# Hybrid transformer block with recurrence, attention, gating and feed-forward layer

A Trainium2 kernel in Tile, and a series of changes to it. Each change is traced through the code, then its result is given.

The kernel takes 512 tokens of width 1024 through recurrent, attention and gating branches, a merge, and a feed-forward layer with 22 feature rows of 128. Most float32 matmul operands are split into a `hi` part (ScalarE copy) and a `lo` part (VectorE subtraction), and TensorE adds three products into PSUM. Most weights outside `pairs` follow `wlist`: `unit()` hands out one entry and `wload` prepares up to two entries beyond it, mostly in rings of three "hi" and three "lo" tiles. The down projection forms most of its result from seven block products, `products(1)` to `products(7)`: `fo_sum` combines feature blocks a11, a12, a21 and a22, in place except for `s1`, `prep` splits the operands, and accumulating DMAs combine the weight blocks. SBUF tiles share slots by tag, and the framework derives semaphores and slot waits from the order in which the code reads and writes each tile.

## The inputs

The reference program's inputs, by name, type and shape:

~~~text
x: float32 [1, 512, 1024]
g_pre_mix: float32 [1, 1024]
g_post_mix: float32 [1, 1024]
g_pre_ffn: float32 [1, 1024]
g_post_ffn: float32 [1, 1024]
w_in: float32 [1, 1024, 9776]
gmlp_ln_g: float32 [1, 1024]
gmlp_ln_b: float32 [1, 1024]
gmlp_ws: float32 [1, 4, 128, 128]
gmlp_bs: float32 [1, 4, 128]
nsa_pe_k: float32 [1, 32, 64]
nsa_pe_v: float32 [1, 32, 64]
nsa_wk1: float32 [1, 2048, 256]
nsa_wk2: float32 [1, 256, 64]
nsa_wv1: float32 [1, 2048, 256]
nsa_wv2: float32 [1, 256, 64]
rnn_conv_w: float32 [1, 4, 1024]
rnn_conv_b: float32 [1, 1024]
rnn_wa: float32 [1, 16, 64, 64]
rnn_ba: float32 [1, 1024]
rnn_wx: float32 [1, 16, 64, 64]
rnn_bx: float32 [1, 1024]
rnn_lam: float32 [1, 1024]
w_br_a: float32 [1, 1024, 1024]
w_br_b: float32 [1, 1024, 1024]
w_br_c: float32 [1, 1024, 1024]
w_o: float32 [1, 1024, 1024]
w_ffn_in: float32 [1, 1024, 5632]
w_ffn_out: float32 [1, 2816, 1024]
~~~

## The kernel

This version passes the check below. Parts that the changes do not touch are left out, as marked.

~~~python
from contextlib import ExitStack, nullcontext
import concourse.bass as bass
import concourse.tile as tile
from concourse import mybir
from concourse._compat import with_exitstack
import concourse._compat as _compat
def _quiet(msg, *args, **kwargs):
    pass
_compat.warn_once_per_call_stack = _quiet
_compat.log.warn_once_per_call_stack = _quiet
try:
    import concourse.bass as _b
    _b.log.warn_once_per_call_stack = _quiet
except Exception:
    pass
F32 = mybir.dt.float32
F32R = mybir.dt.float32r
I32 = mybir.dt.int32
AF = mybir.ActivationFunctionType
OP = mybir.AluOpType
PSUM = bass.MemoryType.PSUM
S = 512
D = 1024
NK = 8
G = 4
NCMP = 31
NFF = 22
EPS = 1e-6
GELU_K = 0.044715
GELU_C = 0.7978845608028654
V_PRE, V_POST, V_PREF, V_POSTF, V_LNG, V_LNB = 0, 8, 16, 24, 32, 40
V_CW, V_CB, V_BA, V_BX, V_LAM = 48, 80, 88, 96, 104
NVEC = 112
T_XR, T_U, T_CMP, T_QKV, T_MG = 0, 16, 24, 28, 40
OUT_SHAPE = (S, D)
@with_exitstack
def hybrid_block(ctx: ExitStack, tc: tile.TileContext, A, out):
    nc = tc.nc
    V, SC, GP, PE, SY = nc.vector, nc.scalar, nc.gpsimd, nc.tensor, nc.sync
    const = ctx.enter_context(tc.tile_pool(name="const", bufs=1))
    mid = ctx.enter_context(tc.tile_pool(name="mid", bufs=1))
    stage = ctx.enter_context(tc.tile_pool(name="stage", bufs=2))
    merge = ctx.enter_context(tc.tile_pool(name="merge", bufs=1))
    wts = ctx.enter_context(tc.tile_pool(name="wts", bufs=2))
    big = ctx.enter_context(tc.tile_pool(name="big", bufs=1))
    early = tc.tile_pool(name="early", bufs=1)
    shared = early.__enter__()
    phase = [None]
    TAGS = {"h": 4, "y": 4, "m": 2}
    PHASES = ({"slab": 3, "wab": 2, "vt": 2, "xc": 1}, {"q": 2, "k": 1, "v": 1, "P": 2, "yb": 2, "mask": 1}, {"mo": 4, "x": 2, "gb": 1, "f": 1, "w2": 1})
    BANKS = [{"mm": 6, "tr": 2}, {"mm": 3, "sc": 2, "tr": 2, "o": 1}, {"mm": 6, "tr": 2}]
    psum = [None, None, None]
    def next_banks(i):
        if psum[0]:
            psum[0].__exit__(None, None, None)
        psum[0] = tc.tile_pool(name=f"psum{i}", bufs=1, space=PSUM, reuse_waits="tile")
        psum[1:] = psum[0].__enter__(), BANKS[i]
    def next_phase(i):
        if phase[0]:
            phase[0].__exit__(None, None, None)
        if i == 2:
            early.__exit__(None, None, None)
        phase[0] = tc.tile_pool(name=f"phase{i}", bufs=1, reuse_waits="tile")
        pool = phase[0].__enter__()
        for t in PHASES[i]:
            phase_pool[t] = (pool, PHASES[i][t])
    phase_pool = {}
    cnt = [0]
    def nm(s):
        cnt[0] += 1
        return f"{s}_{cnt[0]}"
    def slab(name, dt=F32, tag="slab", shape=(4, S)):
        pool, bufs = (merge if tag == "m" else big, TAGS[tag]) if tag in TAGS else phase_pool[tag]
        return pool.tile([128, *shape], dt, tag=tag, name=nm(name), bufs=bufs)
    def row(name, dt=F32, tag="row"):
        return mid.tile([128, S], dt, tag=tag, name=nm(name), bufs={"row": 6, "q32": 2, "tg": 2}[tag])
    def bank(tag):
        return psum[1].tile([128, S], F32, tag=tag, name=nm(tag), bufs=psum[2][tag])
    class Pair:
        def __init__(self, name, dt=F32, tag="slab"):
            self.t = [slab(name, dt, tag) for _ in range(2)]
        def __getitem__(self, k):
            return self.t[k // 4][:, k % 4, :]
    def f32(ap):
        return ap.bitcast(F32)
    def split(src, hi, lo, lo_eng=None):
        res["hi"] = SC.activation(hi, src, AF.Copy)
        e = lo_eng or V
        if e is GP:
            GP.tensor_sub(lo, src, f32(hi))
        else:
            res["lo"] = V.tensor_sub(lo, src, f32(hi))
    res = {}
    wlist = []
    def w_in(*tiles):
        wlist.extend((A["w_in"][t], None) for t in tiles)
    wlist += [(A["w_v"][i], None) for i in range(8)]
    w_in(T_CMP, *range(T_XR, T_XR + 8, 2))
    wlist.append((A["w_gate"], "gate"))
    w_in(*range(T_XR + 1, T_XR + 8, 2), T_CMP + 1, *range(T_XR + 8, T_XR + 16, 2), *range(T_XR + 9, T_XR + 16, 2),
         T_CMP + 2, T_CMP + 3)
    w_in(T_MG + 16, T_MG + 17)
    for j in range(8):
        wlist.append((A["w_br"][2, j], None))
        if j < 6:
            w_in(T_MG + 18 + j)
    w_in(*range(T_U, T_U + 8), *range(T_QKV, T_QKV + 3))
    wlist += [(A["w_vp"][0, i], None) for i in range(2)]
    FILL = (3, 2, 3, 8)
    fill = []
    for j in range(8):
        fill += [(A["w_in"][T_MG + j], None), (A["w_br"][0, j], None)]
    for g in range(G):
        wlist += fill[:FILL[g]]
        fill = fill[FILL[g]:]
        if g < G - 1:
            w_in(*range(T_QKV + 3 * g + 3, T_QKV + 3 * g + 6))
        if g == 1:
            wlist += [(A["w_vp"][1, i], None) for i in range(2)]
    w_in(T_MG + 8, T_MG + 9)
    for j in range(8):
        wlist.append((A["w_br"][1, j], None))
        if j < 6:
            w_in(T_MG + 10 + j)
    wlist += [(A["w_o"][k], t) for k, t in enumerate(["h"] * 4 + ["f"] + ["m"] * 2 + [None])]
    HEAD, LASTV = 2, 2
    wlist += [(A["w_fi"][i], "h" if i < 4 else None) for i in range(2 * HEAD)]
    W0 = len(wlist) - 2 * HEAD
    wlimit = [len(wlist)]
    NQ, NP = 4, NFF // 2
    NS = 2 * NQ
    fo = {}
    for n in (1, 2, 5, 3, 6, 7, 4):
        if n in (6, 7, 4):
            wlist.append((A["w_fo"][NP + NS + (6, 7, 4).index(n)], None))
        wlist += [((n, q), None) for q in range(NQ)]
    wlist += [(A["w_fo"][i], None) for i in range(NS, NP)]
    wready = {}
    wnext = [0]
    wfirst = []
    def wload(upto):
        while wnext[0] < min(upto, wlimit[0]):
            i = wnext[0]
            ap, tag = wlist[i]
            if isinstance(ap, tuple):
                hi = wts.tile([128, 1024], F32R, tag="hi", name=nm("hi"), bufs=3)
                lo = wts.tile([128, 1024], F32R, tag="lo", name=nm("lo"), bufs=3)
                fo["prep"](*ap, hi, lo)
                wready[i] = (hi, lo)
                wnext[0] += 1
                continue
            raw = stage.tile([128, 1024], F32, tag="raw", name=nm("raw"), bufs=2)
            parts = [slice(0, 512), slice(512, 1024)] if i == 0 else [slice(0, 1024)]
            for n, p in enumerate(parts):
                (SC if i == n == 0 else SY).dma_start(raw[:, p], ap[:, p])
                if i == 0:
                    x_in(n + 1)
            if tag == "gate":
                hi = lo = wts.tile([128, 1024], F32R, tag="hi", name=nm("hi"), bufs=3)
                SC.activation(hi, raw, AF.Copy)
                r, h = (t.rearrange("p (k m) -> p k m", m=128)[:, :, 64:] for t in (raw, hi))
                V.tensor_sub(h, r, f32(h))
                wready[i] = (hi, lo)
                wnext[0] += 1
                continue
            if tag:
                u = slab("u", F32R, tag, (2, 1024))
                hi, lo = u[:, 0], u[:, 1]
            else:
                hi = wts.tile([128, 1024], F32R, tag="hi", name=nm("hi"), bufs=3)
                lo = wts.tile([128, 1024], F32R, tag="lo", name=nm("lo"), bufs=3)
            todo = [(raw[:, p], hi[:, p], lo[:, p], V) for p in parts]
            if i == 0:
                wfirst.extend(todo)
            else:
                split(*todo[0])
            wready[i] = (hi, lo)
            wnext[0] += 1
    wcur = [0]
    def unit():
        i = wcur[0]
        wcur[0] += 1
        wload(i + 3)
        return wready.pop(i)
    def passes(ps, hi, lo, xh, xl, m=128, n0=0, n1=S):
        t = 0
        for k in range(NK):
            for w, x in ((hi, xh), (hi, xl), (lo, xh)):
                res["mm"] = PE.matmul(ps[:m, n0:n1], w[:, k * 128:k * 128 + m], x[k][:, n0:n1], start=(t == 0),
                          stop=(t == 3 * NK - 1))
                t += 1
                if t % 6 == 0 and t < 3 * NK:
                    yield
    def matrix(ps, xh, xl, m=128):
        hi, lo = unit()
        yield from passes(ps, hi, lo, xh, xl, m)
    next_phase(0)
    next_banks(0)
    def const0(shape, name):
        return phase_pool["slab"][0].tile(shape, F32, name=name, bufs=1)
    xt = Pair("xt", tag="m")
    def x_in(k):
        SY.dma_start(xt[k], A["xT"][:, k, :])
    x_in(0)
    vec = const0([128, NVEC], "vec")
    SY.dma_start(vec, A["vec"])
    wload(1)
    ones = const0([128, 128], "ones")
    V.memset(ones, 1.0)
    warm = const.tile([128, 1], F32, name="warm")
    V.memset(warm, 0.0)
    SC.activation(warm, warm, AF.Exp)
    ident = const.tile([128, 128], F32, name="ident")
    GP.memset(ident, 0.0)
    GP.affine_select(ident, ident, pattern=[[-1, 128]], compare_op=OP.not_equal, fill=1.0,
                     base=0, channel_multiplier=1)
    cmask = shared.tile([128, 4, 32], F32, name="cmask")
    GP.memset(cmask, 0.0)
    GP.affine_select(cmask, cmask, pattern=[[128, 4], [-16, 32]], compare_op=OP.is_ge,
                     fill=-1e30, base=-31, channel_multiplier=1)
    V.memset(cmask[:, :, 31:32], -1e30)
    seen = const.tile([128, 1], F32, name="seen")
    GP.memset(seen, 1.0)
    GP.affine_select(seen, seen, pattern=[[0, 1]], compare_op=OP.is_ge, fill=0.0, base=-31,
                     channel_multiplier=1)
    def rsqrt(dst, src, n, scale, eps):
        a = const.tile([128, 8], F32, tag="rs_a", name=nm("rs_a"), bufs=2)[:, :n]
        ib = const.tile([128, 8], I32, tag="rs_i", name=nm("rs_i"), bufs=2)[:, :n]
        t = const.tile([128, 8], F32, tag="rs_t", name=nm("rs_t"), bufs=2)[:, :n]
        V.tensor_scalar(a, src, scale, eps, op0=OP.mult, op1=OP.add)
        V.tensor_scalar(ib, a.bitcast(I32), 1, None, op0=OP.logical_shift_right)
        V.tensor_scalar(dst.bitcast(I32), ib, -1.0, float(0x5F3759DF), op0=OP.mult, op1=OP.add)
        for _ in range(3):
            V.tensor_mul(t, dst, dst)
            V.scalar_tensor_tensor(t, t, -0.5, a, op0=OP.mult, op1=OP.mult)
            V.scalar_tensor_tensor(dst, t, 1.5, dst, op0=OP.add, op1=OP.mult)
    def rsqrt2(dst, src, n, under=None):
        a = const.tile([128, 8], F32, tag="rs_a", name=nm("rs_a"), bufs=2)[:, :n]
        t = const.tile([128, 8], F32, tag="rs_t", name=nm("rs_t"), bufs=2)
# ... lines 240 to 250 left out
    def spread(ps, col):
        for c in range(4):
            PE.matmul(ps[:, c * 128:(c + 1) * 128], col[:, c:c + 1].to_broadcast([128, 128]), ident,
                      start=True, stop=True)
# ... lines 255 to 259 left out
    def scaled(k):
        g = vec[:, V_PRE + k:V_PRE + k + 1]
        SC.activation(gh[k], xt[k], AF.Copy, scale=g)
        V.scalar_tensor_tensor(gl[k], xt[k], g, f32(gh[k]), op0=OP.mult, op1=OP.subtract)
# ... lines 264 to 279 left out
    ssx = const.tile([128, 4], F32, name="ssx")
    rstd = const.tile([128, 4], F32, name="rstd")
    rmul = const.tile([128, 3, 4], F32, name="rmul")
# ... lines 283 to 337 left out
    def gelu2(x, dst, c=None):
        s = row("gs")
        SC.activation(s, x, AF.Square, scale=GELU_K ** 0.5 if c is None else rmul[:, 0, c:c + 1])
        V.scalar_tensor_tensor(s, s, 1.0, x, op0=OP.add, op1=OP.mult)
        SC.activation(s, s, AF.Tanh, scale=GELU_C if c is None else rmul[:, 1, c:c + 1])
        V.scalar_tensor_tensor(dst, s, 1.0, x, op0=OP.add, op1=OP.mult)
    wab = {}
    def load_wab():
        raw = slab("wabr", shape=(2, NK, 128))
        SY.dma_start(raw, A["wab"])
        hi = slab("wabh", F32R, "wab", (2, NK, 128))
        lo = slab("wabl", F32R, "wab", (2, NK, 128))
        wab["hi"], wab["lo"] = hi, lo
        for _ in range(4):
            yield
        for k in range(0, NK, 2):
            split(raw[:, :, k:k + 2], hi[:, :, k:k + 2], lo[:, :, k:k + 2])
            yield
# ... lines 356 to 364 left out
        def cw(w):
            return vec[:, V_CW + 8 * w + k:V_CW + 8 * w + k + 1]
# ... lines 367 to 404 left out
    def rg_tile(b, c):
        ps = bank("mm")
        yield from matrix(ps, hh, hl)
        gelu2(ps, rec[b]["GG"][:, c, :])
        rec[b]["gelu"] = c + 1
    def rec_out(b):
        yc["h", b], yc["l", b] = slab("ych", F32R, "y"), slab("ycl", F32R, "y")
        for c in range(4):
            while rec[b].get("gelu", 0) <= c:
                yield
            y = row("yc32")
            V.tensor_mul(y, rec[b]["TI"][:, c, :], rec[b]["GG"][:, c, :])
            split(y, yc["h", b][:, c, :], yc["l", b][:, c, :])
            yield
# ... lines 419 to 437 left out
        def product(c, i, kk, t, hi, lo):
            k = 2 * i + kk
            x, w = ((gh, hi), (gl, hi), (gh, lo))[t]
            res["mm"] = PE.matmul(b[c], x[k][:, c * 128:(c + 1) * 128], w[:, kk * 512:kk * 512 + 512],
                                  start=(k == 0 and t == 0), stop=(k == NK - 1 and t == 2))
# ... lines 443 to 464 left out
    def v_norm():
        st = const0([128, 4, 2, 6], "bnst")
        ag = const.tile([128, 4, 2], F32, name="bnag")
        sd = const.tile([128, 2, 4], F32, name="bnsd")
# ... lines 469 to 483 left out
    def u_tile(j):
# ... lines 485 to 496 left out
        cb = shared.tile([128, 1, 128], F32, tag="cb", name=nm("cb"), bufs=2)
# ... lines 498 to 507 left out
    gates = shared.tile([128, 4, 64], F32, name="gates")
    kcb = shared.tile([128, G, 64], F32, name="kcb")
    vch = shared.tile([128, S], F32R, name="vch")
    vcl = shared.tile([128, S], F32R, name="vcl")
# ... lines 512 to 532 left out
    def cmp_tile(i):
# ... lines 534 to 537 left out
        X = comp[kv]
# ... lines 539 to 551 left out
    def compress(kv):
# ... lines 553 to 559 left out
        X = [slab("x1", shape=(G, 8, 32)), comp[kv]]
# ... lines 561 to 614 left out
    def q_tile(g, p):
        if p == 0:
            at[g] = dict(q=slab("q", F32R, "q"), q32=[None, None])
        Q = at[g]["q"]
# ... lines 619 to 629 left out
    def k_tile(g):
        K = slab("K", F32R, "k", (2, 2, S))
        at[g]["k"] = K
        ps = bank("mm")
        yield from matrix(ps, hh, hl)
        for br in range(2):
            src = ps[64 * br:64 * br + 64]
            for h in range(2):
                SC.activation(K[64 * h:64 * h + 64, 0, br, :], src, AF.Copy)
            for h in range(2):
                V.tensor_sub(K[64 * h:64 * h + 64, 1, br, :], src, f32(K[64 * br:64 * br + 64, 0, br, :]))
        yield
    def v_pair(n):
        us = [unit() for _ in range(2)]
        bs = [bank("mm") for _ in range(2)]
        for c in range(4):
# ... lines 646 to 654 left out
            if c == 1:
                while n == 1 and 1 not in done:
                    yield
                VV = slab("V", F32R, "v", (4, 2, 2, 2, 64))
# ... lines 659 to 665 left out
    def cmp_attn(g):
# ... lines 667 to 674 left out
        P = row("pc").rearrange("p (a h n) -> p a h n", a=4, h=4)
        P3 = P.rearrange("p a h n -> p (a h) n")
        st = mid.tile([128, 2, 4, 4], F32, tag="pcst", name=nm("pcst"), bufs=2)
# ... lines 678 to 694 left out
        PT = [row("pct", F32R) for _ in range(2)]
# ... lines 696 to 707 left out
    class Unit:
        po = {}
        def __init__(self, g, a, brs):
            self.g, self.a, self.brs, self.n = g, a, brs, 128 * (a + 1)
            self.blocks = [(br, kt) for br in brs for kt in range(a + 1)]
            self.pt = {}
        def part(self, j, br):
            o = self.brs.index(br) * self.n
            return self.T[:, j, o:o + self.n]
        def scores(self, j):
            g, a, n, brs = self.g, self.a, self.n, self.brs
            w = len(brs)
            if j == 0:
                self.T = slab("P", tag="P")
                self.st = mid.tile([128, 3, 4, w], F32, tag="ast", name=nm("ast"), bufs=3)
# ... lines 723 to 746 left out
        def turn(self, br, kt):
            pt = bank("tr")
            for j in range(4):
                PE.transpose(pt[:, j * 128:(j + 1) * 128], self.part(j, br)[:, kt * 128:(kt + 1) * 128], ident)
            ph, pl = row("ph", F32R), row("pl", F32R)
            split(pt, ph, pl)
            self.pt[br, kt] = ph, pl
# ... lines 754 to 769 left out
    def mask_in():
        mask[0] = slab("mask", tag="mask", shape=(S,))
        GP.memset(mask[0], 0.0)
        GP.affine_select(mask[0][:, 384:], mask[0][:, 384:], pattern=[[-1, 128]], compare_op=OP.is_ge,
                         fill=-1e30, base=0, channel_multiplier=1)
    def attention(fills):
        slot = [0]
        LAG_T, LAG_V, LAG_C, LAG_K = 3, 3, 4, 3
        def steps(g, slots):
            units = [Unit(g, 0, (0, 1)), Unit(g, 1, (0, 1))] + [Unit(g, a, (br,)) for a in range(2, 4) for br in range(2)]
            SQ = [(n, j) for n in range(len(units)) for j in range(4)]
            TQ = [(n, b) for n, u in enumerate(units) for b in u.blocks]
            VQ = list(TQ)
# ... lines 783 to 818 left out
        def cmp_step():
            wait[0] += 1
            if wait[0] % LAG_C == 0:
                next(nxt[0], None)
        def compressed(g):
            yield from cmp_attn(g)
            cmp_done.add(g)
# ... lines 826 to 851 left out
    def yb_split(tile, k0, k1):
        if k0 == 0:
            yb["h"], yb["l"] = Pair("ybh", F32R, "y"), Pair("ybl", F32R, "y")
        ks = list(range(k0, k1))
        for w in tile:
            if ks:
                k = ks.pop(0)
                split(yb["y"][k], yb["h"][k], yb["l"][k])
            yield w
        for k in ks:
            split(yb["y"][k], yb["h"][k], yb["l"][k])
    mg = {}
    def gate_part(b, j):
        ps = bank("mm")
        yield from matrix(ps, hh, hl)
        t = row("tg", tag="tg")
        mg[b, j] = t
        res["tanh"] = SC.activation(t, ps, AF.Tanh, scale=0.5)
# ... lines 870 to 885 left out
    def rows_in():
        gb = slab("gb", tag="gb", shape=(2, D))
        res["gb"] = gb
        SC.dma_start(gb[:, 0], bass.AP(tensor=A["grow"].tensor, offset=A["grow"].offset, ap=[[0, 128], [1, D]]))
# ... lines 890 to 892 left out
        V.tensor_scalar(gb[:, 1], gb[:, 1], -0.5, None, op0=OP.mult)
        xs = [slab("xr", tag="x", shape=(2, D)) for _ in range(2)]
        for i in range(2):
            SC.dma_start(xs[i], A["x"][:, 2 * i:2 * i + 2, :])
        res["x"] = [xs[c // 2][:, c % 2, :] for c in range(4)]
        res["ss"] = const.tile([128, 4, 4], F32, name="ss")
# ... lines 899 to 901 left out
    def wo_pass(c0):
# ... lines 903 to 906 left out
        for k in range(NK):
# ... lines 908 to 910 left out
            for c in (c0, c0 + 1):
                q = slice(c * 128, (c + 1) * 128)
                for f in range(2):
                    fs = slice(f * 512, f * 512 + 512)
                    for t, (x, w) in enumerate(((mg["h"], hi), (mg["h"], lo), (mg["l"], hi))):
                        res["mm"] = PE.matmul(b[c, f], x[k][:, q], w[:, fs], start=(k == 0 and t == 0),
                                  stop=(k == NK - 1 and t == 2))
                yield
        res["wo", c0] = b
    ff = {"h": {}, "l": {}, "r": []}
    def wo_norm(c0):
# ... lines 922 to 950 left out
        for f in range(2):
            for c in cs:
                n = row("xn")
                fs = slice(f * 512, f * 512 + 512)
                res["xn"] = V.scalar_tensor_tensor(n, res["x"][c][:, fs], ss[:, 3, c:c + 1], gb[:, 1, fs],
                                       op0=OP.mult, op1=OP.mult)
                pt = res.pop("pt", None) or bank("tr")
# ... lines 958 to 960 left out
                q = slice(c * 128, (c + 1) * 128)
                if c == c0 and f == 0:
                    ff["x", c0 // 2] = slab("xf", tag="m" if c0 else "f", shape=(2, 4, 256))
                t = ff["x", c0 // 2][:, f, :, (c - c0) * 128:(c - c0) * 128 + 128]
                SC.activation(t, pt.rearrange("p (k t) -> p k t", k=4), AF.Copy)
                split(t, res["fh"].t[f][:, :, q], res["fl"].t[f][:, :, q])
                if c0 == 0:
                    res["fhi"] = res["hi"]
                yield 1
                if c0 and (c, f) == (c0, 1):
                    yield 1
    def f_raw(j):
        if j % 4 == 0:
            ff["t"] = ff["slab", j // 4] = (ff["f0"] if j == 0 else slab("f", tag=["f", "gb"][j // 4 - 1]) if j < 12 else
                       ff["hf"][j // 4 - 3] if j < 20 else ff["raw"][1].rearrange("p u (a n) -> p (u a) n", n=S))
        ff["r"].append(ff["t"][:, j % 4, :])
        return ff["r"][j]
    def ffn_out(j, pg, pu):
        s = row("silu")
        res["silu"] = SC.activation(s, pg, AF.Silu)
        V.tensor_mul(f_raw(j), s, pu)
    def f_split(i):
        t = slab("fs", F32R, "mo" if i == NP - 1 else "y", (2, 2, S))
        for j in range(2):
            ff["h"][2 * i + j], ff["l"][2 * i + j] = t[:, j, 0, :], t[:, j, 1, :]
            split(ff["r"][2 * i + j], t[:, j, 0, :], t[:, j, 1, :])
    def ffn_head(n):
        us, bs = [], []
        for i in range(2 * n):
            us.append(unit())
            bs.append(bank("mm"))
            yield from passes(bs[i], *us[i], res["fh"], res["fl"], n1=256)
            yield
        z, y = ff["zy"] = bank("mm")[:, :256], bank("mm")
        yield from product_parts(z, n, "a11", 11)
        yield from product_parts(y[:, :256], n, "a12", 21)
        for j in range(n):
            for k0 in range(0, NK, 4):
                for i in (2 * j, 2 * j + 1):
                    hi, lo = us[i]
                    for k in range(k0, k0 + 4):
                        for t, (w, x) in enumerate(((hi, res["fh"]), (hi, res["fl"]), (lo, res["fh"]))):
                            PE.matmul(bs[i][:, 256:], w[:, k * 128:k * 128 + 128], x[k][:, 256:], start=(k == t == 0),
                                      stop=(k == NK - 1 and t == 2))
                        if k % 2:
                            yield
            ffn_out(j, bs[2 * j], bs[2 * j + 1])
    def tokens():
        x1, x2 = ff["x", 0], ff["x", 1]
        b11, b21, b12, b22 = (x.rearrange("p h k t -> p h (k t)")[:, i] for x in (x1, x2) for i in range(2))
        src = {1: b11, 2: b22, 3: b12, 4: b21}
        t = {n: slab("t", F32R, "mo", (2, 4, 256)) for n in (1, 2, 3, 4)}
        ff["b"].update({n: (t[n][:, 0], t[n][:, 1]) for n in t})
        def make(n):
            if n == 1:
                V.tensor_sub(b11, b11, b12)
            elif n == 3:
                V.scalar_tensor_tensor(b12, b12, -1.0, b22, op0=OP.mult, op1=OP.subtract)
            elif n == 2:
                V.tensor_sub(b22, b22, b11)
            else:
                V.tensor_sub(b21, b21, b22)
        def halve(n):
            split(src[n], *(t[n].rearrange("p i k t -> p i (k t)")[:, i] for i in range(2)))
        return make, halve
    def first_weights():
        ff["raw"] = [slab("rawp", tag="w2", shape=(2, 1024))]
        pair_load(HEAD)
        for _ in range(9):
            yield
        w = [tuple(wts.tile([128, 1024], F32R, tag=t, name=nm(t), bufs=3) for t in ("hi", "lo")) for _ in range(3)]
        ff["ring"] = w
        ff["prep"] = pair_prep(HEAD)
        for _ in range(4):
            next(ff["prep"])
            yield
    def last_weights():
        for _ in range(4):
            yield
        with tc.issue_after(res["xr"].ins), tc.issue_after(res["root0"].ins):
            next(ff["prep"], None)
        yield
        while ("x", 1) not in ff:
            yield
        ff["f0"] = slab("f", tag="m")
        yield
    def begin_pairs():
        make, halve = tokens()
        make(1)
        yield 1
        halve(1)
        yield 1
        pair_buffers()
# ... lines 1054 to 1056 left out
        yield 1
        halve(2)
        yield 1
        halve(3)
        make(4)
        ff["raw"].append(slab("rawp", tag="m", shape=(2, 1024)))
        pair_load(HEAD + 1)
        yield 1
        yield 1
        halve(4)
        yield 1
    wa = {}
    def pair_buffers():
        first = slab("f", tag="h")
        ff["unit"] = [slab("u", F32R, "h", (2, 1024)) for _ in range(2)]
        ff["hf"] = [first, slab("f", tag="h")]
        ff["ring"] += [(u[:, 0], u[:, 1]) for u in ff["unit"]]
    def pair_load(j):
        if HEAD <= j < NFF:
            SY.dma_start(ff["raw"][(j - HEAD) % 2], A["w_fi"][2 * j:2 * j + 2].rearrange("u p n -> p u n"))
    def pair_prep(j):
        if j >= NFF:
            return
        raw = ff["raw"][(j - HEAD) % 2]
        r4 = raw.rearrange("p u (h n) -> p (u h) n", h=2)
        a11, a12, a21, a22 = (r4[:, i] for i in range(4))
        g = [ff["ring"][(3 * (j - HEAD) + i) % 5] for i in range(3)]
        w = wa[j] = {}
        def halves(u, *names):
            for i, n in enumerate(names):
                w[n] = tuple(t[:, 512 * i:512 * i + 512] for t in u)
        split(raw[:, 0], *g[0])
        halves(g[0], "a11", "a12")
        s13 = stage.tile([128, 1024], F32, tag="raw", name=nm("s13"), bufs=2)
        V.tensor_tensor(s13.rearrange("p (i n) -> p i n", i=2), r4[:, 0:4:3], a21[:, None, :].to_broadcast([128, 2, 512]),
                        op=OP.subtract)
        yield
        split(s13, *g[1])
        halves(g[1], "s3", "s1")
        yield
        w["a22"] = row("a22h", F32R, "tg"), row("a22l", F32R, "q32")
        split(a22, *w["a22"])
        V.tensor_add(a21, s13[:, 512:], a11)
        yield
        V.tensor_sub(a22, a12, a21)
        yield
        split(raw[:, 1], *g[2])
        halves(g[2], "s2", "s4")
        pair_load(j + 2)
        yield
    def product_parts(ps, j, a, b, start=True):
        (hi, lo), (xh, xl) = wa[j][a], ff["b"][b]
        for k in range(4):
            for t, (w, x) in enumerate(((hi, xh), (hi, xl), (lo, xh))):
                res["mm"] = PE.matmul(ps, w[:, k * 128:k * 128 + 128], x[:, k], start=(start and k == t == 0),
                                      stop=(k == 3 and t == 2), skip_group_check=True)
            if k % 2:
                yield
    def pairs():
        def product(*a):
            for _ in product_parts(*a):
                pass
        def last(j):
            z, r1, r2 = wa[j]["z"], wa[j]["r1"], wa[j]["r2"]
            product(z, j, "a22", 4, False)
            SC.activation(r2[:, :256], z, AF.Copy)
            V.tensor_mul(f_raw(j), r1, r2)
            del wa[j]
        for j in range(HEAD, NFF):
            prep = pair_prep(j + 1)
            z, y = ff["zy"] if j == HEAD else (bank("mm")[:, :256], bank("mm"))
            r1, r3 = row("r1"), row("r3")
            if j == NFF - 2:
                down_load("c", 0, "w2")
            if j > HEAD:
                product(z, j, "a11", 11)
            if j == NFF - 1:
                down_load("c", 2, "y")
            SC.activation(r1[:, :256], z, AF.Copy)
            yield
            product(y[:, 256:], j, "s1", 1, j > HEAD)
            SC.activation(r3[:, :256], y[:, 256:], AF.Copy)
            if j == NFF - 1:
                down_load("b", 0, "mo")
            next(prep, None)
            yield
            if j > HEAD:
                last(j - 1)
            next(prep, None)
            yield
            product(z, j, "s2", 2, False)
            SC.activation(r1[:, 256:], z, AF.Copy)
            if j == NFF - 1:
                down_load("b", 2, "mo")
            next(prep, None)
            yield
            if j > HEAD:
                product(y[:, :256], j, "a12", 21, False)
            next(prep, None)
            yield
            product(y[:, 256:], j, "s4", 22, False)
            V.tensor_add(r1, y, r1)
            res["silu"] = SC.activation(r1, r1, AF.Silu)
            next(prep, None)
            yield
            r2 = row("r2")
            product(z, j, "s3", 3, False)
            SC.activation(r2[:, 256:], z, AF.Copy)
            V.tensor_add(r2[:, 256:], r2[:, 256:], r3[:, :256])
            wa[j].update(z=z, r1=r1, r2=r2)
            next(prep, None)
            yield
        down_begin()
        wlimit[0] = len(wlist)
        wload(2 * HEAD + W0 + 1)
        ff["last"] = last
        yield
    def fo_rows(k, h, q):
        w = A["w_fo"][NP * h + 2 * q:NP * h + 2 * q + 2].rearrange("u p n -> p u n")
        return w[:, :, 512 * k:512 * k + 512]
    def down_load(name, q, tag):
        t = slab("bs", tag=tag, shape=(2, 2, S))
        k, h = {"c": (0, 0), "b": (1, 0), "d": (1, 1)}[name]
        for i in range(2):
            fo[name, q + i] = t[:, i]
            (GP if name == "d" else SY).dma_start(t[:, i], fo_rows(k, h, q + i))
    def down_add(name, q, k, h):
        GP.dma_start(fo[name, q], fo_rows(k, h, q), accum_op=OP.add)
    def down_begin():
        s1 = slab("fs1", tag="y", shape=(NQ, 2, 256))
        for q in range(NQ):
            f = ff["slab", q]
            for i in range(2):
                for h in range(2):
                    fo[f"a{h + 1}{i + 1}", q] = f[:, i:4:2, 256 * h:256 * h + 256]
            fo["s1", q] = s1[:, q]
        fo["n"] = 0
        fo["a"] = {}
        def prep(n, q, hi, lo):
            a, b, after = {1: ("a11", "c", (0, 1)), 2: ("a12", "b", None), 5: ("s1", "c", (1, 1)),
                           6: ("a11", "c", (1, 0)), 3: ("a12", "d", (0, 1)), 7: ("a21", "d", None),
                           4: ("a22", "c", None)}[n]
            e = (2, 3, 0, 1)[fo["n"] % 4]
            fo["n"] += 1
            split(fo[b, q], *(t.rearrange("p (i n) -> p i n", i=2) for t in (hi, lo)))
            if after:
                down_add(b, q, *after)
            u = ff["unit"][e // 2][:, e % 2].rearrange("p (l i t) -> p l i t", l=2, i=2)
            fo["a"][n, q] = u[:, 0], u[:, 1]
            split(fo[a, q], u[:, 0], u[:, 1])
        fo["prep"] = prep
    def fo_sum(name, q):
        if name == "s3":
            V.scalar_tensor_tensor(fo["a21", q], fo["a22", q], -1.0, fo["a11", q], op0=OP.mult, op1=OP.subtract)
            return
        d, x, y, op = {"s1": ("s1", "a21", "a22", OP.subtract), "s2": ("a11", "s1", "a11", OP.subtract),
                       "s4": ("a12", "a12", "a11", OP.add)}[name]
        V.tensor_tensor(fo[d, q], fo[x, q], fo[y, q], op=op)
    def down():
        w, x, z = ([bank(t) for _ in range(2)] for t in ("tr", "mm", "mm"))
        y = []
        s1, s5 = [row("s1", tag="tg") for _ in range(2)], [row("s5", tag="q32") for _ in range(2)]
        late = slab("late", tag="y")
        s12, res["gf"] = ([late[:, i + m] for m in range(2)] for i in (0, 2))
        begun = set()
        with tc.issue_after(res["silu"].ins):
            SC.activation(warm, warm, AF.Sqrt)
        def mac(ps, *ops):
            for i, (a, b) in enumerate(ops):
                PE.matmul(ps, a, b, start=id(ps) not in begun, stop=i == len(ops) - 1, skip_group_check=True)
                begun.add(id(ps))
        def block(h, c, i, hi, lo):
            ps = {(0, 0): y, (0, 1): w, (1, 0): z, (1, 1): x}[c // 2, h][c % 2]
            q = slice(c * 128, (c + 1) * 128)
            for kk in range(2):
                ah, al = ff["h"][2 * i + kk][:, q], ff["l"][2 * i + kk][:, q]
                bh, bl = (t[:, kk * 512:kk * 512 + 512] for t in (hi, lo))
                mac(ps, (ah, bh), (ah, bl), (al, bh))
        def product(n, q):
            ps = {1: z, 6: z, 7: z, 4: z, 2: y, 5: w, 3: w}[n]
            bh, bl = unit()
            ah, al = fo["a"].pop((n, q))
            for i in range(2):
                f = slice(512 * i, 512 * i + 512)
                for m in range(2):
                    t = slice(128 * m, 128 * m + 128)
                    mac(ps[m], (ah[:, i, t], bh[:, f]), (ah[:, i, t], bl[:, f]), (al[:, i, t], bh[:, f]))
        def plain(h, i):
            u = unit()
            for c in range(4):
                block(h, c, i, *u)
        def close(h, c):
            ss = res["ss"]
            if "y" not in res:
                res["y"] = Pair("yo", tag="mo")
            yo = res["y"].t[h][:, c, :]
            ps, s = {(0, 0): (y, s1), (0, 1): (w, s12), (1, 0): (z, None), (1, 1): (x, s5)}[c // 2, h]
            j = row("junk")
            if s:
                V.tensor_add(yo, ps[c % 2], s[c % 2])
                SC.activation(j, yo, AF.Square, accum_out=ss[:, h, c:c + 1])
                V.tensor_mul(yo, yo, res["gf"][h])
            else:
                SC.activation(j, ps[c % 2], AF.Square, accum_out=ss[:, h, c:c + 1])
                V.tensor_mul(yo, ps[c % 2], res["gf"][h])
            if h == 1:
                V.tensor_scalar(ss[:, 3, c:c + 1], ss[:, 1, c:c + 1], 1.0 / D, EPS, op0=OP.mult, op1=OP.add)
                return
            t = const.tile([128, 3], F32, tag="cl", name=nm("cl"), bufs=2)
            root, a, u = (t[:, i:i + 1] for i in range(3))
            r = ss[:, 2, c:c + 1]
            SC.activation(root, ss[:, 0, c:c + 1], AF.Sqrt, scale=1.0 / D, bias=ss[:, 3, c:c + 1])
            V.tensor_scalar(a, ss[:, 0, c:c + 1], 1.0 / D, ss[:, 3, c:c + 1], op0=OP.mult, op1=OP.add)
            V.reciprocal(r, root)
            V.scalar_tensor_tensor(u, r, a, r, op0=OP.mult, op1=OP.mult)
            V.scalar_tensor_tensor(r, u, -3.0, r, op0=OP.add, op1=OP.mult)
            cut = [(0, 0, 512), (1, 0, 512)] if c < 3 else [(0, 0, 512), (1, 0, 256), (1, 256, 512)]
            for n, (i, lo, hi) in enumerate(cut):
                yo = res["y"].t[i][:, c, lo:hi]
                fs = slice(i * 512 + lo, i * 512 + hi)
                V.scalar_tensor_tensor(yo, yo, r, res["x"][c][:, fs], op0=OP.mult, op1=OP.add)
                (SC if n == 1 else SY).dma_start(out[c * 128:(c + 1) * 128, fs], yo)
        def products(n, *work):
            work = list(work)
            for q in range(NQ):
                product(n, q)
                for f in work[-(-q * len(work) // NQ):-(-(q + 1) * len(work) // NQ)]:
                    f[0](*f[1:])
        def sums(name):
            return [(fo_sum, name, q) for q in range(NQ)]
        def vector(i):
            SC.dma_start(res["gf"][i], bass.AP(tensor=A["grow"].tensor, offset=A["grow"].offset + 2 * D + 512 * i,
                                               ap=[[0, 128], [1, 512]]))
        def halve(i):
            V.tensor_scalar(res["gf"][i], res["gf"][i], -0.5, None, op0=OP.mult)
        def bridge():
            ff["last"](NFF - 1)
            y.extend(bank("mm") for _ in range(2))
        products(1, (bridge,), *sums("s1"))
        for m in range(2):
            SC.activation(s1[m], z[m], AF.Copy)
        for q in (0, 2):
            down_load("d", q, "mo")
        products(2, *sums("s2"))
        products(5, *sums("s4"))
        for m in range(2):
            SC.activation(s5[m], w[m], AF.Copy)
        products(3, (f_split, NS), (vector, 0), (vector, 1), *sums("s3"))
        plain(1, NS)
        products(6, (f_split, NS + 1), (halve, 0), (halve, 1), (f_split, NS + 2))
        for m in range(2):
            SC.activation(s12[m], z[m], AF.Copy, scale=-1.0)
        plain(1, NS + 1)
        products(7)
        for m in range(2):
            V.tensor_sub(s5[m], s5[m], z[m])
        plain(1, NS + 2)
        products(4, *((close, 1, c) for c in range(4)))
        us = [unit() for _ in range(NS, NP)]
        for c in range(4):
            for i, u in enumerate(us):
                block(0, c, NS + i, *u)
            close(0, c)
    def run(main, side=None, rate=1.0):
        credit = 0.0
        late = []
        for m in main:
            for w in m:
                for x in late:
                    x[0] -= 1
                if late and late[0][0] <= 0:
                    if next(late[0][1], 0) == 0:
                        late.pop(0)
                if w:
                    late.append([w, m])
                    break
                credit += rate
                while side is not None and credit >= 1.0:
                    credit -= 1.0
                    if next(side, 0) == 0:
                        side = None
            credit += rate
        for _, m in late:
            for _ in m:
                pass
        if side is not None:
            for _ in side:
                pass
    def seq(*gens):
        for g in gens:
            for _ in g:
                yield 1
    def both(a, b):
        for _ in a:
            next(b, None)
            yield 1
        for _ in b:
            yield 1
    def four(tile, b):
        return [tile(b, c) for c in range(4)]
    def qkv(g):
        return [q_tile(g, 0), q_tile(g, 1), k_tile(g)] + ([v_pair(g // 2)] if g % 2 == 0 else [])
    def branch(b, y, j0=0, j1=8):
        r = []
        for j in range(j0, j1):
            r += [gate_part(b, j), branch_part(b, j, y)]
        return r
    def ahead_of(b, y):
        return [x for j in range(8) for x in [branch_part(b, j, y)] + ([gate_part(b, j + 2)] if j < 6 else [])]
    run([v_half(0), v_half(1), cmp_tile(0)], seq(norm(), load_wab()))
    run(four(xr_tile, 0) + [gate_tile()])
# ... lines 1368 to 1380 left out
    for g in range(G):
        fills.append(fill[:FILL[g]])
        fill = fill[FILL[g]:]
        if g < G - 1:
# ... lines 1385 to 1402 left out
def _tiles(w):
    k, n = w.shape
    return w.reshape(k // 128, 128, n // 128, 128).transpose(2, 1, 0, 3)
def _cols(v):
    return v.reshape(-1, 128).T
def _layout(inp):
    import numpy as np
# ... lines 1410 to 1460 left out
def kernel(**inputs):
# ... lines 1462 to 1467 left out
    for name, a in arrays.items():
        feed[f"in_{name}"] = a
        aps[name] = nc.dram_tensor(f"in_{name}", a.shape, mybir.dt.from_np(a.dtype), kind="ExternalInput").ap()
    out = nc.dram_tensor("out", (S, D), F32, kind="ExternalOutput").ap()
# ... lines 1472 to 1476 left out
~~~

## The check

Each version is built for the chip and then run in the instruction-level simulator with its race detector on. The run must end, and the outputs must be finite and agree with the reference within bounds. A version can fail by a data race (a PSUM bank conflict among them), a semaphore race, a deadlock, NaN or inf, wrong values, a read of memory that it has not written, or a refusal by the build. The simulator fills memory that was never written with NaN and refuses most reads of bytes that still belong to an earlier tile. Tile gives a tile its slot at its first write; tiles of one tag take their slots in the order in which the code first writes them, while other ready work may be reordered; a deadlock over slots is found when the kernel is built.

## Change 1, to the kernel above

~~~diff
--- before.py
+++ after.py
@@ -1301,9 +1301,9 @@
         products(5, *sums("s4"))
         for m in range(2):
             SC.activation(s5[m], w[m], AF.Copy)
-        products(3, (f_split, NS), (vector, 0), (vector, 1), *sums("s3"))
+        products(3, (f_split, NS), (vector, 0), (f_split, NS + 1), (vector, 1))
         plain(1, NS)
-        products(6, (f_split, NS + 1), (halve, 0), (halve, 1), (f_split, NS + 2))
+        products(6, (f_split, NS + 2), (halve, 0), (halve, 1))
         for m in range(2):
             SC.activation(s12[m], z[m], AF.Copy, scale=-1.0)
         plain(1, NS + 1)
~~~

The change drops `sums("s3")` from `products(3, ...)` and moves the last two `f_split` calls earlier, with `f_split(NS + 1)` now beside `products(3)` and `f_split(NS + 2)` second to none in `products(6)`. Two things are to be checked: whether `fo["a21", q]` holds the combination that `products(7)` needs, and whether the "y" slots suffice for `f_split(NS + 1)` at its earlier place.

The only branch of `fo_sum` that writes `fo["a21", q]` is "s3", and the diff removes its call. The calls that remain, "s1", "s2" and "s4", write `s1`, `a11` and `a12`. After "s2" the view `a11` holds a21 - a22 - a11, so the "s3" line produced -a22 - (a21 - a22 - a11), which is a11 - a21. Now `7: ("a21", "d", None)` splits the plain a21 rows for all four q, and `products(7)` adds the wrong product to `z`.

Tag "y" has four slots. From the end of `pairs` its first writes are `down_load("c", 2, "y")`, `fs1`, `f_split(NS)`, `late` through `vector(0)`, then `f_split(NS + 1)`. The fifth tile needs one release. The last reader of `fs1` is `prep` for (5, 3), entry 11 counted from (1, 0), prepared by the `unit()` of entry 9 inside `products(5)`. The slot is free in time, so the build goes through.

`z` reaches `close(0, c)` directly and `close(1, c)` through `s5` for c = 2 and 3. Token rows 256 to 511 come out finite and wrong.

Verdict: it gives wrong values.

Result: the version gave wrong values.

~~~text
output 0 (1, 512, 1024): relative error 4.748e-01 (under 2e-2 is asked for); farthest at (0, 372, 662): -1.0791740417480469 for 5.916166305541992
~~~

## Change 2, to the kernel above

~~~diff
--- before.py
+++ after.py
@@ -980,7 +980,7 @@
         res["silu"] = SC.activation(s, pg, AF.Silu)
         V.tensor_mul(f_raw(j), s, pu)
     def f_split(i):
-        t = slab("fs", F32R, "mo" if i == NP - 1 else "y", (2, 2, S))
+        t = slab("fs", F32R, "w2" if i == NS else "y", (2, 2, S))
         for j in range(2):
             ff["h"][2 * i + j], ff["l"][2 * i + j] = t[:, j, 0, :], t[:, j, 1, :]
             split(ff["r"][2 * i + j], t[:, j, 0, :], t[:, j, 1, :])
~~~

The change makes `f_split` take its tile for `i == NS` from tag "w2", and its tile for `i == NP - 1` from "y" instead of "mo". Two things are to be checked: whether the four "y" slots serve the tiles of that tag in their new order, and whether the "w2" slot held by `fo["c", 0]` and `fo["c", 1]` can be released before work that depends on `f_split(NS)` must proceed.

Tag "y" now takes, in first-write order, `down_load("c", 2, "y")`, `fs1`, `late` through `vector(0)`, `f_split(NS + 1)` and `f_split(NS + 2)`: five tiles for four slots. The last reader of `fs1` is `prep` for (5, 3), run inside `products(5)`. The fifth tile is written in `products(6)`, so this tag serves.

Tag "w2" has one slot. `down_load("c", 0, "w2")` fills it with `fo["c", 0]` and `fo["c", 1]`, which `4: ("a22", "c", None)` still reads. `f_split(NS)`, called in `products(3)`, must wait for `prep` of (4, 0) and (4, 1).

`plain(1, NS)` reads that split, and `plain(1, NS + 1)` and `plain(1, NS + 2)` accumulate behind it in the same banks `w` and `x`. `products(6)` and `products(7)` use `z` and can pass, but the three plain weights keep all three "hi" slots. So (4, 0) waits for "hi", "hi" for `plain(1, NS)`, that for `f_split(NS)`, that for "w2", and "w2" for (4, 0). The circle is closed, and the build cannot place the tiles.

Verdict: it deadlocks.

Result: the version deadlocked.

~~~text
DeadlockException: Deadlock detected!
Tile fs_1397_9546 (needed by I-9547, InstActivation from kernel.py::87) is waiting for a slot of tag 'w2' of pool 'phase2' (bufs=1); all of that tag's slots are held by bs_1338_9020.
Tile hi_1427_9816 (needed by I-9818, InstActivation from kernel.py::87) is waiting for a slot of tag 'hi' of pool 'wts' (bufs=3); all of that tag's slots are held by hi_1401_9575, hi_1413_9690, hi_1425_9800.
Tile raw_1447_9960 (needed by I-9961, InstDMACopy from kernel.py::155) is waiting for a slot of tag 'raw' of pool 'stage' (bufs=2); all of that tag's slots are held by raw_1439_9914, raw_1443_9937.
If the tiles on a line above must be live at the same time, raise bufs= for their tag or give some of them another tag.
  line 1472, in kernel: with tile.TileContext(nc) as tc:
~~~

## Change 3, to the kernel above

This one passes the check and is taken as given; a later change starts from it.

~~~diff
--- before.py
+++ after.py
@@ -1198,9 +1198,14 @@
                            4: ("a22", "c", None)}[n]
             e = (2, 3, 0, 1)[fo["n"] % 4]
             fo["n"] += 1
-            split(fo[b, q], *(t.rearrange("p (i n) -> p i n", i=2) for t in (hi, lo)))
+            if b:
+                src = fo[b, q]
+            else:
+                src = stage.tile([128, 2, S], F32, tag="raw", name=nm("raw"), bufs=2)
+                SY.dma_start(src, fo_rows(1, 0, q))
+            split(src, *(t.rearrange("p (i n) -> p i n", i=2) for t in (hi, lo)))
             if after:
-                down_add(b, q, *after)
+                GP.dma_start(src, fo_rows(*after, q), accum_op=OP.add)
             u = ff["unit"][e // 2][:, e % 2].rearrange("p (l i t) -> p l i t", l=2, i=2)
             fo["a"][n, q] = u[:, 0], u[:, 1]
             split(fo[a, q], u[:, 0], u[:, 1])
~~~

## Change 4, to the kernel above

~~~diff
--- before.py
+++ after.py
@@ -1206,11 +1206,15 @@
             split(fo[a, q], u[:, 0], u[:, 1])
         fo["prep"] = prep
     def fo_sum(name, q):
-        if name == "s3":
-            V.scalar_tensor_tensor(fo["a21", q], fo["a22", q], -1.0, fo["a11", q], op0=OP.mult, op1=OP.subtract)
-            return
-        d, x, y, op = {"s1": ("s1", "a21", "a22", OP.subtract), "s2": ("a11", "s1", "a11", OP.subtract),
-                       "s4": ("a12", "a12", "a11", OP.add)}[name]
+        if "prep" not in fo:
+            down_begin()
+        if ("s1", q) not in fo:
+            for i in range(2):
+                for h in range(2):
+                    fo[f"a{h + 1}{i + 1}", q] = ff["slab", q][:, i:4:2, 256 * h:256 * h + 256]
+            fo["s1", q] = fo["s1"][:, q]
+        d, x, y, op = {"s1": ("s1", "a21", "a22", OP.subtract), "s3": ("a21", "a11", "a21", OP.subtract),
+                       "s2": ("a11", "s1", "a11", OP.subtract), "s4": ("a12", "a12", "a11", OP.add)}[name]
         V.tensor_tensor(fo[d, q], fo[x, q], fo[y, q], op=op)
     def down():
         w, x, z = ([bank(t) for _ in range(2)] for t in ("tr", "mm", "mm"))
~~~

The change rewrites `fo_sum` so that "s3" is computed as `a11` minus `a21`, and adds setup of `down_begin` and the `fo` views on first use. Two things are to be checked: whether the added setup leaves the views made by `down_begin` intact, and whether `fo["a11", q]` and `fo["a21", q]` hold the operands the new "s3" formula needs when `sums("s3")` runs.

`pairs` still calls `down_begin()` after its loop, before the `wload` that prepares (1, 0). That call sets `fo["prep"]`, the sixteen `a` views and `fo["s1", q]` for q = 0 to 3. Every `fo_sum` call comes later, in `down`, so `"prep" not in fo` and `("s1", q) not in fo` are both false each time. The added setup never executes, and the views stay as made.

The sums run in the order "s1" in `products(1)`, "s2" in `products(2)`, "s4" in `products(5)`, "s3" in `products(3)`, which `down` calls after `products(5)`. "s1" is a21 - a22. "s2" writes s1 - a11 over `fo["a11", q]`, so that view holds a21 - a22 - a11 when "s3" reads it. The old line gave -a22 - (a21 - a22 - a11) = a11 - a21. The new one gives (a21 - a22 - a11) - a21 = -a22 - a11. With a11 = 1, a21 = 2, a22 = 3 these are -1 and -4.

`prep` for (7, q) splits this block, and `products(7)` adds its product to `z`. `close` carries `z` and `s5` into token rows 256 to 511, which are wrong.

Verdict: it gives wrong values.

Result: the version gave wrong values.

~~~text
output 0 (1, 512, 1024): relative error 4.345e-01 (under 2e-2 is asked for); farthest at (0, 291, 744): -4.568338871002197 for 0.7955062389373779
~~~

## Change 5, on top of change 3

~~~diff
--- before.py
+++ after.py
@@ -130,9 +130,9 @@
     NQ, NP = 4, NFF // 2
     NS = 2 * NQ
     fo = {}
-    for n in (1, 2, 5, 3, 6, 7, 4):
-        if n in (6, 7, 4):
-            wlist.append((A["w_fo"][NP + NS + (6, 7, 4).index(n)], None))
+    for n in (1, 2, 5, 6, 3, 7, 4):
+        if n == 4:
+            wlist += [(A["w_fo"][NP + i], None) for i in range(NS, NP)]
         wlist += [((n, q), None) for q in range(NQ)]
     wlist += [(A["w_fo"][i], None) for i in range(NS, NP)]
     wready = {}
@@ -980,7 +980,7 @@
         res["silu"] = SC.activation(s, pg, AF.Silu)
         V.tensor_mul(f_raw(j), s, pu)
     def f_split(i):
-        t = slab("fs", F32R, "mo" if i == NP - 1 else "y", (2, 2, S))
+        t = slab("fs", F32R, "w2" if i == NS else "y", (2, 2, S))
         for j in range(2):
             ff["h"][2 * i + j], ff["l"][2 * i + j] = t[:, j, 0, :], t[:, j, 1, :]
             split(ff["r"][2 * i + j], t[:, j, 0, :], t[:, j, 1, :])
@@ -1126,18 +1126,14 @@
             prep = pair_prep(j + 1)
             z, y = ff["zy"] if j == HEAD else (bank("mm")[:, :256], bank("mm"))
             r1, r3 = row("r1"), row("r3")
-            if j == NFF - 2:
-                down_load("c", 0, "w2")
             if j > HEAD:
                 product(z, j, "a11", 11)
-            if j == NFF - 1:
-                down_load("c", 2, "y")
             SC.activation(r1[:, :256], z, AF.Copy)
             yield
             product(y[:, 256:], j, "s1", 1, j > HEAD)
             SC.activation(r3[:, :256], y[:, 256:], AF.Copy)
             if j == NFF - 1:
-                down_load("b", 0, "mo")
+                down_load(0)
             next(prep, None)
             yield
             if j > HEAD:
@@ -1147,7 +1143,7 @@
             product(z, j, "s2", 2, False)
             SC.activation(r1[:, 256:], z, AF.Copy)
             if j == NFF - 1:
-                down_load("b", 2, "mo")
+                down_load(1)
             next(prep, None)
             yield
             if j > HEAD:
@@ -1166,7 +1162,9 @@
             wa[j].update(z=z, r1=r1, r2=r2)
             next(prep, None)
             yield
-        down_begin()
+            if j >= NFF - NQ:
+                fo_sum("s1", j - NFF + NQ)
+                fo_sum("s3", j - NFF + NQ)
         wlimit[0] = len(wlist)
         wload(2 * HEAD + W0 + 1)
         ff["last"] = last
@@ -1174,16 +1172,14 @@
     def fo_rows(k, h, q):
         w = A["w_fo"][NP * h + 2 * q:NP * h + 2 * q + 2].rearrange("u p n -> p u n")
         return w[:, :, 512 * k:512 * k + 512]
-    def down_load(name, q, tag):
-        t = slab("bs", tag=tag, shape=(2, 2, S))
-        k, h = {"c": (0, 0), "b": (1, 0), "d": (1, 1)}[name]
+    def down_load(m):
+        t = slab("bs", tag="mo", shape=(2, 2, S))
         for i in range(2):
-            fo[name, q + i] = t[:, i]
-            (GP if name == "d" else SY).dma_start(t[:, i], fo_rows(k, h, q + i))
-    def down_add(name, q, k, h):
-        GP.dma_start(fo[name, q], fo_rows(k, h, q), accum_op=OP.add)
+            q = 2 * (m % 2) + i
+            fo["c" if m < 2 else "d", q] = t[:, i]
+            SY.dma_start(t[:, i], fo_rows(m // 2, m // 2, q))
     def down_begin():
-        s1 = slab("fs1", tag="y", shape=(NQ, 2, 256))
+        s1 = slab("fs1", tag="w2", shape=(NQ, 2, 256))
         for q in range(NQ):
             f = ff["slab", q]
             for i in range(2):
@@ -1193,7 +1189,7 @@
         fo["n"] = 0
         fo["a"] = {}
         def prep(n, q, hi, lo):
-            a, b, after = {1: ("a11", "c", (0, 1)), 2: ("a12", "b", None), 5: ("s1", "c", (1, 1)),
+            a, b, after = {1: ("a11", "c", (0, 1)), 2: ("a12", None, None), 5: ("s1", "c", (1, 1)),
                            6: ("a11", "c", (1, 0)), 3: ("a12", "d", (0, 1)), 7: ("a21", "d", None),
                            4: ("a22", "c", None)}[n]
             e = (2, 3, 0, 1)[fo["n"] % 4]
@@ -1211,11 +1207,10 @@
             split(fo[a, q], u[:, 0], u[:, 1])
         fo["prep"] = prep
     def fo_sum(name, q):
-        if name == "s3":
-            V.scalar_tensor_tensor(fo["a21", q], fo["a22", q], -1.0, fo["a11", q], op0=OP.mult, op1=OP.subtract)
-            return
-        d, x, y, op = {"s1": ("s1", "a21", "a22", OP.subtract), "s2": ("a11", "s1", "a11", OP.subtract),
-                       "s4": ("a12", "a12", "a11", OP.add)}[name]
+        if "prep" not in fo:
+            down_begin()
+        d, x, y, op = {"s1": ("s1", "a21", "a22", OP.subtract), "s3": ("a21", "a11", "a21", OP.subtract),
+                       "s2": ("a11", "s1", "a11", OP.subtract), "s4": ("a12", "a12", "a11", OP.add)}[name]
         V.tensor_tensor(fo[d, q], fo[x, q], fo[y, q], op=op)
     def down():
         w, x, z = ([bank(t) for _ in range(2)] for t in ("tr", "mm", "mm"))
@@ -1297,26 +1292,25 @@
         def bridge():
             ff["last"](NFF - 1)
             y.extend(bank("mm") for _ in range(2))
-        products(1, (bridge,), *sums("s1"))
+        products(1, (bridge,))
         for m in range(2):
             SC.activation(s1[m], z[m], AF.Copy)
-        for q in (0, 2):
-            down_load("d", q, "mo")
         products(2, *sums("s2"))
-        products(5, *sums("s4"))
+        products(5, (down_load, 2), *sums("s4"), (down_load, 3))
         for m in range(2):
             SC.activation(s5[m], w[m], AF.Copy)
-        products(3, (f_split, NS), (vector, 0), (vector, 1), *sums("s3"))
-        plain(1, NS)
-        products(6, (f_split, NS + 1), (halve, 0), (halve, 1), (f_split, NS + 2))
+        products(6, (f_split, NS), (vector, 0), (f_split, NS + 1), (vector, 1))
         for m in range(2):
             SC.activation(s12[m], z[m], AF.Copy, scale=-1.0)
-        plain(1, NS + 1)
-        products(7)
+        products(3, (f_split, NS + 2))
+        products(7, (halve, 0), (halve, 1))
         for m in range(2):
             V.tensor_sub(s5[m], s5[m], z[m])
-        plain(1, NS + 2)
-        products(4, *((close, 1, c) for c in range(4)))
+        for i in range(NS, NP):
+            plain(1, i)
+        for c in range(4):
+            close(1, c)
+        products(4)
         us = [unit() for _ in range(NS, NP)]
         for c in range(4):
             for i, u in enumerate(us):
~~~

The change reorders the down-projection products and their weights, computes "s1" and "s3" inside `pairs`, streams one weight block through `stage`, and reassigns the "w2", "y" and "mo" tiles. Two things are to be checked: whether the "w2" slot can pass from `ff["raw"][0]` to `fs1` and then to `f_split(NS)`, and whether `yo` can obtain "mo" slots in `close(1, c)` before `products(4)`.

Tag "w2" has one slot, first written by `ff["raw"][0]`, then `fs1`, then `f_split(NS)`. `ff["raw"][0]` takes the even pairs, and its last use is `pair_prep(20)` in trip 19. `fo_sum("s1", 0)` of trip 18 waits for it. `pair_prep(20)` reads neither `fs1` nor slabs 0 to 3, so it is ready work that can run ahead and free the slot. Each "s3" follows its "s1" while `a11` is still original, giving a11 - a21. The last reader of `fs1` is `prep` for (5, 3), entry 11, prepared by the `unit()` of entry 9; `f_split(NS)` follows entry 12.

Tag "mo" has four slots, held by the tiles of `tokens`. `down_load(0)` and `down_load(1)` follow the last products with 1 and 2. The tiles of 3 and 4 end in trip 21 and `bridge`, before the two "d" loads in `products(5)`. The last reader of "d" is `prep` for (7, 3), entry 23, prepared by the `unit()` of entry 21. `close(1, 0)` comes later and writes `yo` for h = 1 into a freed "d" slot; `close(0, 0)` can take the other. Neither waits for "c", which (4, q) still reads.

Tag "y" now takes `late` and two splits, within its four slots.

Verdict: it passes the check.

Result: the version passed the check.

## Change 6, to the kernel above

~~~diff
--- before.py
+++ after.py
@@ -1166,7 +1166,9 @@
             wa[j].update(z=z, r1=r1, r2=r2)
             next(prep, None)
             yield
-        down_begin()
+            q = (j - 6) // 4
+            if q >= 0 and j % 4 in (2, 3):
+                fo_sum(("s1", "s3")[j % 4 - 2], q)
         wlimit[0] = len(wlist)
         wload(2 * HEAD + W0 + 1)
         ff["last"] = last
@@ -1183,13 +1185,8 @@
     def down_add(name, q, k, h):
         GP.dma_start(fo[name, q], fo_rows(k, h, q), accum_op=OP.add)
     def down_begin():
-        s1 = slab("fs1", tag="y", shape=(NQ, 2, 256))
-        for q in range(NQ):
-            f = ff["slab", q]
-            for i in range(2):
-                for h in range(2):
-                    fo[f"a{h + 1}{i + 1}", q] = f[:, i:4:2, 256 * h:256 * h + 256]
-            fo["s1", q] = s1[:, q]
+        s1 = slab("fs1", tag="w2", shape=(NQ, 2, 256))
+        fo["s1"] = s1
         fo["n"] = 0
         fo["a"] = {}
         def prep(n, q, hi, lo):
@@ -1206,11 +1203,15 @@
             split(fo[a, q], u[:, 0], u[:, 1])
         fo["prep"] = prep
     def fo_sum(name, q):
-        if name == "s3":
-            V.scalar_tensor_tensor(fo["a21", q], fo["a22", q], -1.0, fo["a11", q], op0=OP.mult, op1=OP.subtract)
-            return
-        d, x, y, op = {"s1": ("s1", "a21", "a22", OP.subtract), "s2": ("a11", "s1", "a11", OP.subtract),
-                       "s4": ("a12", "a12", "a11", OP.add)}[name]
+        if "prep" not in fo:
+            down_begin()
+        if ("s1", q) not in fo:
+            for i in range(2):
+                for h in range(2):
+                    fo[f"a{h + 1}{i + 1}", q] = ff["slab", q][:, i:4:2, 256 * h:256 * h + 256]
+            fo["s1", q] = fo["s1"][:, q]
+        d, x, y, op = {"s1": ("s1", "a21", "a22", OP.subtract), "s3": ("a21", "a11", "a21", OP.subtract),
+                       "s2": ("a11", "s1", "a11", OP.subtract), "s4": ("a12", "a12", "a11", OP.add)}[name]
         V.tensor_tensor(fo[d, q], fo[x, q], fo[y, q], op=op)
     def down():
         w, x, z = ([bank(t) for _ in range(2)] for t in ("tr", "mm", "mm"))
@@ -1292,7 +1293,7 @@
         def bridge():
             ff["last"](NFF - 1)
             y.extend(bank("mm") for _ in range(2))
-        products(1, (bridge,), *sums("s1"))
+        products(1, (bridge,))
         for m in range(2):
             SC.activation(s1[m], z[m], AF.Copy)
         for q in (0, 2):
@@ -1301,9 +1302,9 @@
         products(5, *sums("s4"))
         for m in range(2):
             SC.activation(s5[m], w[m], AF.Copy)
-        products(3, (f_split, NS), (vector, 0), (vector, 1), *sums("s3"))
+        products(3, (f_split, NS), (vector, 0), (f_split, NS + 1), (vector, 1))
         plain(1, NS)
-        products(6, (f_split, NS + 1), (halve, 0), (halve, 1), (f_split, NS + 2))
+        products(6, (f_split, NS + 2), (halve, 0), (halve, 1))
         for m in range(2):
             SC.activation(s12[m], z[m], AF.Copy, scale=-1.0)
         plain(1, NS + 1)
~~~

The change computes "s1" and "s3" inside `pairs`, moves `fs1` to tag "w2", rewrites the "s3" formula, and shifts the later `f_split` calls forward. Two things are to be checked: whether `fo["a11", q]` and `fo["a21", q]` hold the right values at each early sum and at `products(7)`, and whether the single "w2" slot can serve `ff["raw"][0]`, `fs1` and `down_load("c", 0, "w2")` in first-write order.

Trips run from j = 2 to 21. "s1" for q runs at j = 6, 10, 14, 18 and "s3" one trip later. Row 4q + 3 is written by `last(4q + 3)` in trip 4q + 4, so slab q is complete. `a11` is still original, because "s2" runs in `products(2)`; "s3" therefore leaves a11 - a21, and `products(3)` no longer touches it. The values hold.

Tag "w2" has one slot and three tiles: `ff["raw"][0]`, then `fs1` (first write in the code at j = 6), then the `bs` tile of `down_load("c", 0, "w2")` at j = 20. `pair_prep(20)` ends the use of `ff["raw"][0]` in trip 19, and `fs1` takes the slot. It is read until `prep` for (5, 3).

`prep` for (1, 0) starts with `split(fo["c", 0], ...)`, so its "hi" tile waits for `bs`. The "hi" tile of (2, 3) comes later in that tag's order, so product (2, 3) waits too. `prep` calls 7 and 11, (2, 3) and (5, 3), share one quarter of `ff["unit"]`, so (5, 3) cannot read `fs1` before that product. `bs` waits for `fs1`, `fs1` for (5, 3), (5, 3) for product (2, 3), and that for `bs`: a deadlock.

Verdict: it deadlocks.

Result: the version deadlocked.

~~~text
DeadlockException: Deadlock detected!
Tile bs_1339_9029 (needed by I-9030, InstDMACopy from kernel.py::1184) is waiting for a slot of tag 'w2' of pool 'phase2' (bufs=1); all of that tag's slots are held by fs1_1229_7547.
Tile raw_1424_9798 (needed by I-9799, InstDMACopy from kernel.py::155) is waiting for a slot of tag 'raw' of pool 'stage' (bufs=2); all of that tag's slots are held by raw_1400_9575, raw_1413_9693.
Tile fs_1410_9668 (needed by I-9669, InstActivation from kernel.py::87) is waiting for a slot of tag 'mo' of pool 'phase2' (bufs=4); all of that tag's slots are held by bs_1349_9173, bs_1350_9203, bs_1377_9365, bs_1378_9368.
If the tiles on a line above must be live at the same time, raise bufs= for their tag or give some of them another tag.
  line 1473, in kernel: with tile.TileContext(nc) as tc:
~~~

## Change 7, to the kernel above

~~~diff
--- before.py
+++ after.py
@@ -1166,7 +1166,9 @@
             wa[j].update(z=z, r1=r1, r2=r2)
             next(prep, None)
             yield
-        down_begin()
+            q = (j - 6) // 4
+            if q >= 0 and j % 4 in (2, 3):
+                fo_sum(("s1", "s3")[j % 4 - 2], q)
         wlimit[0] = len(wlist)
         wload(2 * HEAD + W0 + 1)
         ff["last"] = last
@@ -1183,13 +1185,8 @@
     def down_add(name, q, k, h):
         GP.dma_start(fo[name, q], fo_rows(k, h, q), accum_op=OP.add)
     def down_begin():
-        s1 = slab("fs1", tag="y", shape=(NQ, 2, 256))
-        for q in range(NQ):
-            f = ff["slab", q]
-            for i in range(2):
-                for h in range(2):
-                    fo[f"a{h + 1}{i + 1}", q] = f[:, i:4:2, 256 * h:256 * h + 256]
-            fo["s1", q] = s1[:, q]
+        s1 = slab("fs1", tag="w2", shape=(NQ, 2, 256))
+        fo["s1"] = s1
         fo["n"] = 0
         fo["a"] = {}
         def prep(n, q, hi, lo):
@@ -1206,11 +1203,15 @@
             split(fo[a, q], u[:, 0], u[:, 1])
         fo["prep"] = prep
     def fo_sum(name, q):
-        if name == "s3":
-            V.scalar_tensor_tensor(fo["a21", q], fo["a22", q], -1.0, fo["a11", q], op0=OP.mult, op1=OP.subtract)
-            return
-        d, x, y, op = {"s1": ("s1", "a21", "a22", OP.subtract), "s2": ("a11", "s1", "a11", OP.subtract),
-                       "s4": ("a12", "a12", "a11", OP.add)}[name]
+        if "prep" not in fo:
+            down_begin()
+        if ("s1", q) not in fo:
+            for i in range(2):
+                for h in range(2):
+                    fo[f"a{h + 1}{i + 1}", q] = ff["slab", q][:, i:4:2, 256 * h:256 * h + 256]
+            fo["s1", q] = fo["s1"][:, q]
+        d, x, y, op = {"s1": ("s1", "a21", "a22", OP.subtract), "s3": ("a21", "a11", "a21", OP.subtract),
+                       "s2": ("a11", "s1", "a11", OP.subtract), "s4": ("a12", "a12", "a11", OP.add)}[name]
         V.tensor_tensor(fo[d, q], fo[x, q], fo[y, q], op=op)
     def down():
         w, x, z = ([bank(t) for _ in range(2)] for t in ("tr", "mm", "mm"))
@@ -1292,7 +1293,7 @@
         def bridge():
             ff["last"](NFF - 1)
             y.extend(bank("mm") for _ in range(2))
-        products(1, (bridge,), *sums("s1"))
+        products(1, (bridge,))
         for m in range(2):
             SC.activation(s1[m], z[m], AF.Copy)
         for q in (0, 2):
~~~

The change computes "s1" and "s3" inside `pairs`, moves `fs1` to tag "w2", rewrites the "s3" formula, and keeps `sums("s3")` in `products(3, ...)`. Two things are to be checked: whether the single "w2" slot can serve `ff["raw"][0]`, `fs1` and `down_load("c", 0, "w2")` in first-write order, and whether `fo["a21", q]` holds the combination that `products(7)` needs after every "s3" call.

Tag "w2" has `bufs` 1. Its first writes in the code are `ff["raw"][0]`, then `fs1` by `fo_sum("s1", 0)` at j = 6, then the `bs` tile of `down_load("c", 0, "w2")` at j = 20. After `pair_prep(20)` the slot passes to `fs1`, which is needed until `prep` splits `fo["s1", 3]` for (5, 3). `bs` must wait for that.

`fo["c", 0]` lies in `bs`. `prep` for (1, 0) copies it into the first "hi" tile of the down projection, and "hi" tiles are first written in code order, so that of (2, 3) stands behind it. Product (2, 3) reads the quarter of `ff["unit"]` that (5, 3) overwrites, being four `prep` calls apart. So `bs` waits for `fs1`, `fs1` for (5, 3), (5, 3) for product (2, 3), and that product for `bs`. No slot can move.

`fo["a21", q]` carries a second fault. The early "s3" leaves a11 - a21, and `sums("s3")` in `products(3)` runs the formula again after "s2", giving (a21 - a22 - a11) - (a11 - a21). `products(7)` would use 2·a21 - a22 - 2·a11. The deadlock is met first, because it is found when the kernel is built.

Verdict: it deadlocks.

Result: the version deadlocked.

~~~text
DeadlockException: Deadlock detected!
Tile bs_1339_9029 (needed by I-9030, InstDMACopy from kernel.py::1184) is waiting for a slot of tag 'w2' of pool 'phase2' (bufs=1); all of that tag's slots are held by fs1_1229_7547.
Tile raw_1424_9802 (needed by I-9803, InstDMACopy from kernel.py::155) is waiting for a slot of tag 'raw' of pool 'stage' (bufs=2); all of that tag's slots are held by raw_1400_9577, raw_1412_9692.
Tile fs_1417_9729 (needed by I-9730, InstActivation from kernel.py::87) is waiting for a slot of tag 'mo' of pool 'phase2' (bufs=4); all of that tag's slots are held by bs_1349_9173, bs_1350_9203, bs_1377_9365, bs_1378_9368.
If the tiles on a line above must be live at the same time, raise bufs= for their tag or give some of them another tag.
  line 1473, in kernel: with tile.TileContext(nc) as tc:
~~~
